# A change to a kernel

A Trainium2 kernel in raw Bass. Each change is traced through the code before it is run; then its result is given, and at the end why.

## The inputs

From the reference program:

~~~python
D_MODEL = 1024
BATCH = 1
SEQ = 256
DEPTH = 2
HGRN_HEADS = 4
HGRN_DIM = 128
HGRN_WIDTH = HGRN_HEADS * HGRN_DIM
RET_HEADS = 4
RET_DIM = 128
RET_WIDTH = RET_HEADS * RET_DIM
SWA_Q_HEADS = 8
SWA_KV_HEADS = 2
SWA_DIM = 64
SWA_Q_WIDTH = SWA_Q_HEADS * SWA_DIM
SWA_KV_WIDTH = SWA_KV_HEADS * SWA_DIM
WINDOW = 128
SWA_BLOCK = 128
N_BRANCHES = 3
CHUNK = 64
ROPE_THETA = 10000.0
N_MEM = 256
X_HEADS = 4
X_DIM = D_MODEL // X_HEADS
PEER_HEADS = 8
PEER_N_KEYS = 128
PEER_N_EXPERTS = PEER_N_KEYS * PEER_N_KEYS
PEER_TOPK = 16
PEER_QDIM = 256
PEER_HALF = PEER_QDIM // 2
PEER_TOK_BLOCK = 128
EPS = 1e-6
NEG_BIG = -1e30
TINY = 1e-30
IN_SIZES = (HGRN_WIDTH,) * 4 + (RET_WIDTH,) * 4 + (SWA_Q_WIDTH, SWA_KV_WIDTH, SWA_KV_WIDTH, N_BRANCHES * D_MODEL)
IN_COLS = int(sum(IN_SIZES))
IN_SPLITS = tuple(int(c) for c in np.cumsum(IN_SIZES)[:-1])
kernel_name = 'hybrid_hgrn2_retnet_swa_peer'
_drawn_inputs = setup_inputs
def setup_inputs(seed: int = 0) -> dict:
    key = jax.random.key(seed)
    ks = jax.random.split(key, 24)
    f32 = jnp.float32
    nrm = lambda k, shape, scale: jax.random.normal(k, shape, f32) * scale
    gain = lambda k, shape: 1.0 + 0.02 * jax.random.normal(k, shape, f32)
    offset = jax.random.randint(ks[2], (BATCH, 1), 0, 4096, dtype=jnp.int32)
    positions = offset + jnp.arange(SEQ, dtype=jnp.int32)[None, :]
    return {
        'x': nrm(ks[0], (BATCH, SEQ, D_MODEL), 1.0),
        'mem': nrm(ks[1], (BATCH, N_MEM, D_MODEL), 1.0),
        'positions': positions,
        'ln_mix': gain(ks[3], (DEPTH, D_MODEL)),
        'w_in': nrm(ks[4], (DEPTH, D_MODEL, IN_COLS), D_MODEL ** -0.5),
        'lb_param': nrm(ks[5], (DEPTH, HGRN_WIDTH), 1.0),
        'hgrn_norm': gain(ks[6], (DEPTH, HGRN_WIDTH)),
        'swa_sinks': nrm(ks[7], (DEPTH, SWA_Q_HEADS), 0.5),
        'w_br_hgrn': nrm(ks[8], (DEPTH, HGRN_WIDTH, D_MODEL), HGRN_WIDTH ** -0.5),
        'w_br_ret': nrm(ks[9], (DEPTH, RET_WIDTH, D_MODEL), RET_WIDTH ** -0.5),
        'w_br_swa': nrm(ks[10], (DEPTH, SWA_Q_WIDTH, D_MODEL), SWA_Q_WIDTH ** -0.5),
        'w_out': nrm(ks[11], (DEPTH, D_MODEL, D_MODEL), D_MODEL ** -0.5),
        'ln_xq': gain(ks[12], (DEPTH, D_MODEL)),
        'ln_xkv': gain(ks[13], (DEPTH, D_MODEL)),
        'w_xq': nrm(ks[14], (DEPTH, D_MODEL, D_MODEL), D_MODEL ** -0.5),
        'w_xk': nrm(ks[15], (DEPTH, D_MODEL, D_MODEL), D_MODEL ** -0.5),
        'w_xv': nrm(ks[16], (DEPTH, D_MODEL, D_MODEL), D_MODEL ** -0.5),
        'w_xo': nrm(ks[17], (DEPTH, D_MODEL, D_MODEL), D_MODEL ** -0.5),
        'ln_ffn': gain(ks[18], (DEPTH, D_MODEL)),
        'peer_wq': nrm(ks[19], (DEPTH, D_MODEL, PEER_HEADS * PEER_QDIM), D_MODEL ** -0.5),
        'peer_keys': nrm(ks[20], (DEPTH, 2, PEER_HEADS, PEER_N_KEYS, PEER_HALF), PEER_HALF ** -0.5),
        'peer_u': nrm(ks[21], (DEPTH, PEER_N_EXPERTS, D_MODEL), D_MODEL ** -0.5),
        'peer_v': nrm(ks[22], (DEPTH, PEER_N_EXPERTS, D_MODEL), PEER_HEADS ** -0.5),
        'ln_final': gain(ks[23], (D_MODEL,)),
    }
def setup_inputs(seed=0):
    import zlib
    import numpy as np
    out = dict(_drawn_inputs(seed))
    spreads = {}
    factors = {'swa_sinks': 4.165, 'ln_xq': 3.651, 'ln_xkv': 3.042, 'ln_final': 2.904}
    for name, (base, spread) in spreads.items():
        noise = np.random.default_rng([zlib.crc32(name.encode()), seed]).standard_normal(out[name].shape)
        drawn = base * np.exp(spread * noise) if base else spread * noise
        out[name] = jnp.asarray(drawn.astype(out[name].dtype))
    for name, factor in factors.items():
        out[name] = (out[name] * factor).astype(out[name].dtype)
    return out
~~~

## The kernel

This version passes the check below. Parts that the changes do not touch are left out, as marked.

~~~python
from contextlib import ExitStack
import numpy as np
import concourse.bass as bass
from concourse import mybir
ALU = mybir.AluOpType
ACT = mybir.ActivationFunctionType
AX = mybir.AxisListType
F32 = mybir.dt.float32
F32R = mybir.dt.float32r
BF16 = mybir.dt.bfloat16
I32 = mybir.dt.int32
U32 = mybir.dt.uint32
# ... lines 13 to 15 left out
T = 256
NT = T // P
# ... lines 18 to 21 left out
HEADS = 4
SWA_DIM = 64
# ... lines 24 to 61 left out
HALF, QUARTER = 64, 32
LEVELS = (0, 1, 2, 4, 8, 16, 32, 64, 128)
def lay_constants():
# ... lines 65 to 86 left out
    level = np.zeros((P, 6, HALF // 2), np.int32)
    for i, m in enumerate(LEVELS[1:7]):
        n = max(2 * m, QUARTER)
        early = s % n
        late = np.arange(n)[np.arange(n) // m % 2 == 1][None, :]
        level[:, i, 0:n // 2] = (early // (2 * m) == late // (2 * m)) & ((early // m) % 2 == 0)
# ... lines 93 to 100 left out
def build(nc, a):
    ctx = ExitStack()
    with ctx:
# ... lines 104 to 106 left out
        def sem(name):
            if name not in sems:
                sems[name] = ctx.enter_context(nc.semaphore(name))
            return sems[name]
# ... lines 111 to 143 left out
        def part(at, *shape, dt=F32, of=arena):
            n = int(np.prod(shape)) // (2 if dt is BF16 else 1)
            v = of[:, at:at + n]
            if of is arena and dt is not F32:
                v = v.bitcast(dt)
            if len(shape) == 1:
                return v
            names = "abcd"[:len(shape)]
            return v.rearrange(f"p ({' '.join(names)}) -> p {' '.join(names)}",
                               **{k: n for k, n in zip(names, shape)})
# ... lines 154 to 158 left out
        rg = part(5632, HEADS, T)
        rgs = part(6656, HEADS, T)
        hf = part(7680, HEADS, T)
        hq = part(8704, HEADS, T)
        hi = part(9728, NT, 512)
        hg = part(10752, HEADS, T)
        wqk = part(11776, 5, T)
        wv = part(14336, NT, P)
        gates = part(14592, 24, T)
        sv_cols = part(20480, T)
        decay = part(20736, HEADS, 3 * P)
        st_own = part(3072, HEADS * NT, P)
        st_across = part(4096, HEADS, P)
        level_mask = part(22272, 6, HALF // 2, dt=I32)
        window = part(23168, 3 * P)
        cosb = part(23552, 2, T)
        sinb = part(24064, 2, T)
        ang = part(2304, T)
        red = part(2816, T)
        posi = part(2816, T, dt=I32)
        rot = part(24576, 2, P)
        rrms = rq
        wp = st
        wpt = part(0, 4, 3 * P)
        cum = part(4608, 4 * T)
        kin = part(5632, 4 * T)
        hgs = rgs
        qin = part(13056, 4 * T)
        left = part(0, 4 * T)
# ... lines 188 to 193 stand in the diff
        h = part(16640, KC, T)
        xq = part(0, KC, T)
        xp = part(2048, 8, N_MEM)
        xpt = part(4096, XH, 2, T)
        mem = part(24832, KC, N_MEM)
        kT = part(11776, KC, N_MEM)
        xv = part(18688, NT, D)
        keys = part(20736, 2 * PH, NK)
        actv = part(0, AHEAD, T)
        kscore = part(10240, 2, NT, SLOTS, NK)
        pq = part(14336, 2 * SLOTS, T)
        cand = part(16640, PH, CANDS)
        candw = part(17536, PH, CANDS)
        hot = part(18688, P, TOPK)
        place = part(20736, 3, P)
        cidx = part(21760, PH, TOPK, dt=U32)
        cij = part(21888, 2, P, dt=U32)
        cbest = part(22272, NT, PH, TOPK)
        gsum = part(22528, NT, PH)
        work = part(22784, NT, SLOTS, NK)
        best = part(23808, NT, PH, 2, TOPK)
        idx = part(24320, NT, PH, 2, TOPK, dt=U32)
        sel = part(22784, NT, 3, P)
        col2 = part(26624, T)
        w_head_r = part(26880, T, of=arena_r)
        one1 = part(5120, 2, BATCH, P, of=o_r)
        one2 = part(24576, 2, BATCH, 2, P, of=arena_r)
        stage = part(1024, 2, NK, CHUNK, of=o_f)
        gate_tiles = part(1024, 2, CHUNKS, GB, CHUNK, of=o_f)
        y_rows = part(0, NT, D)
        product = part(24576, T)
        low_half = part(24832, 2, T)
        gfin = part(25344, D)
        lbp = part(P, DEPTH, HEADS)
        branch_r = [part(0, 3, HEADS, T, of=o_r), part(3072, 3, HEADS, T, of=o_r)]
        mn_r = [part(0, KC, N_MEM, of=o_r), part(2048, KC, N_MEM, of=o_r)]
        xo_r = mn_r
        wide_r = part(0, 2, KC, T, of=o_r)
        u_r = [part(0, KC, T, of=o_r), part(2048, KC, T, of=o_r)]
        v_r = [part(6144, KC, T, of=arena_r), part(8192, KC, T, of=arena_r)]
        hr = [h_r[:, 0], h_r[:, 1]]
        gated_r = [part(0, 2, T, of=o_r), part(512, 2, T, of=o_r)]
        bank = ctx.enter_context(nc.psum_tensor("banks", [P, 8, 512], F32))
        four = bank[:, 0:4, :]
        rinv_p = bank[:, 7, 0:T]
        fold = bank[:, 7, 0:T]
        turn = bank[:, 7, T:2 * T]
        posf = bank[:, 6, 0:T]
        red_p = bank[:, 6, T:2 * T]
        best_p = bank[:, 2, 0:2 * P].rearrange("p (h s k) -> p h s k", h=PH, s=2)
        idx_p = bank[:, 2, 2 * P:4 * P].rearrange("p (h s k) -> p h s k", h=PH, s=2)
        place_p = bank[:, 3, 0:3 * P].rearrange("p (n k) -> p n k", n=3)
        iota_p = bank[:, 3, 3 * P:3 * P + TOPK]
        top_p = bank[:, 3, 3 * P + TOPK:3 * P + 2 * TOPK]
        def pair_of(b):
            return bank[:, b, :].rearrange("p (c t) -> p c t", c=2)
        mixed_2 = part(1024, 2, T)
        mixed = [mixed_2 if s == 2 else bank[:, s, :].rearrange("p (c t) -> p c t", c=2) for s in range(SLOTS)]
        mixed_end = [bank[:, 7 if s == 2 else s, :].rearrange("p (c t) -> p c t", c=2) for s in range(SLOTS)]
        def pview(b, banks, pattern, **k):
# ... lines 254 to 262 stand in the diff
        def row_sum(t):
            return bank[:, 2 * t:2 * t + 2, :].rearrange("p b n -> p (b n)")
        def wide_out(n):
            return bank[:, 4 + n % 2, :].rearrange("p (u t) -> p u t", u=2)
        def table_out(parity):
            return pview(6 - 4 * parity, 2, "p (t u b) -> p t u b", t=BATCH, u=2)
        def batches_of(q):
            n = BATCHES // MIXED
            return range(min(n, q * n // (WOVEN - 1)), min(n, (q + 1) * n // (WOVEN - 1)))
        def bc(ap, axis, n):
            s = list(ap.shape)
            s.insert(axis, n)
            return ap.unsqueeze(axis).to_broadcast(s)
        def loaded(eng, g, s):
            eng.wait_ge(sem(f"slot{s}_loaded"), (g + 1) * 16)
        def used(eng, g, s):
            eng.wait_ge(sem(f"slot{s}_used"), g + 2)
        block = ctx.enter_context(nc.Block())
        @block.sync
        def _(sp):
            sp.dma_start(lbp, a["lb"]).then_inc(sem("lb_loaded"), 16)
            sp.dma_start(smalls[:, :, :], a["small"]).then_inc(sem("small_loaded"), 16)
            def load(g, s):
                sp.dma_start(ring[:, s, :], a["stream"][bass.ds(g * SLOTS + s, 1)].rearrange("a p n -> (a p) n")
                             ).then_inc(sem(f"slot{s}_loaded"), 16)
            load(0, 0)
            for k in range(0, KC, 2):
                sp.dma_start(x[:, k:k + 2, :], a["x"][:, k:k + 2, :]).then_inc(sem(f"x{k}_loaded"), 16)
            load(0, 1)
            for dst, src in ((freq[:, :], a["c_freq"]), (ident[:, :], a["c_ident"]), (iota_f[:, :], a["c_iota"])):
# ... lines 293 to 341 left out
            for n in range(2 * NT):
                sp.wait_ge(sem("final"), n + 1)
                cols = slice(n % 2 * 512, n % 2 * 512 + 512)
                sp.dma_start(a["out"][bass.ds(n // 2, 1), :, cols].rearrange("a p d -> (a p) d"), y_rows[:, n // 2, cols]
# ... lines 346 to 349 left out
        def _(pool):
            def low_part(g, s):
                pool.wait_ge(sem(f"high{s}"), g + 1)
                pool.tensor_tensor(w_lo[:, s, :], ring[:, s, :], w_hi[:, s, :], ALU.subtract
# ... lines 354 to 359 left out
        def _(pe):
            pe.wait_ge(sem("setup_dve"), 1)
            for n in range(24):
                pe.matmul(bank[:, 1, :], zeros[:, :], bc(zeros[:, :], 1, 4), start=True, stop=True)
# ... lines 364 to 386 left out
            for l in range(DEPTH):
                def ev(name, n=1, per=1):
                    pe.wait_ge(sem(name), l * per + n)
# ... lines 390 to 477 left out
                def weighted(values, scores, out0):
                    for hd in range(HEADS):
                        o = pview(out0, 2, "p (h t) -> p h t", h=HEADS)[:, hd, :]
# ... lines 481 to 503 left out
                def window_scores(r):
                    for j in range(2):
                        for t, cols in enumerate((slice(0, P), slice(P, 3 * P))):
                            for half in range(2):
                                p0 = half * SWA_DIM
                                q = wqk[p0:p0 + SWA_DIM, 2 * r + j, t * P:(t + 1) * P]
                                k = wqk[p0:p0 + SWA_DIM, 4, 0:(t + 1) * P]
                                m = pe.matmul(bank[:, 2 * j + half, cols], q, k, start=True, stop=True)
# ... lines 512 to 518 left out
                def window_values(r):
                    ev("win_turned_out", r + 1, 2)
                    for j in range(2):
                        for n, (v, cols) in enumerate(((0, slice(0, P)), (0, slice(P, T)), (1, slice(P, T)))):
                            for half in range(2):
                                p0 = half * SWA_DIM
                                m = pe.matmul(bank[p0:p0 + SWA_DIM, 6 + r, j * T:(j + 1) * T][:, cols],
                                              wv[:, v, p0:p0 + SWA_DIM], wpt[:, 2 * j + half, n * P:(n + 1) * P],
                                              start=(n < 2), stop=(n != 1))
                    m.then_inc(sem("win_summed"), 1)
                ev("ret_rooted")
                ev("sv_out")
                window_scores(0)
                token_group(G_HI, T_HI, hr)
                ev("ret_out")
                if l == 0:
                    rms_sums(square, KC, sem("mem_squared"), 1, bank[:, 6, 0:T]).then_inc(sem("mem_summed"), 1)
                feature_tile(G_HG, 0, T_HG, hr)
                window_turn(0)
                for s in range(1, SLOTS):
                    feature_tile(G_HG, s, T_HG + s, hr)
                if l == 0:
                    pe.wait_ge(sem("mem_rooted"), 1)
                window_values(0)
                window_scores(1)
                group(G_GATE, T_GATE, feature_tile, hr)
                for s in (0, 1):
                    feature_tile(G_GATE + 1, s, T_GATE + 4 + s, hr)
                feature_tile(G_GATE + 1, 2, T_GATE + 6, hr)
                window_turn(1)
                feature_tile(G_GATE + 1, 3, T_GATE + 7, hr)
                window_values(1)
                def level_own():
                    ev("level_ready", 1, 9)
# ... lines 553 to 559 stand in the diff
                    ev("level_ready", i + 1, 9)
                    lt, rt = operands[i % 2]
                    for j in range(HEADS * NT):
                        for rows in level_rows(i):
                            cols = slice(j * P + rows.start, j * P + rows.stop)
                            late = rt[:, cols].rearrange("p (b s m) -> p b s m", s=2, m=LEVELS[i])[:, :, 1, :]
                            m = pe.matmul(late_scores(i)[rows, j], lt[:, cols], late, start=True, stop=True)
                    m.then_inc(sem("level_scored"), 1)
                def level_halves():
                    ev("level_ready", 8, 9)
                    lt, rt = operands[1]
                    for j in range(HEADS * NT):
                        p0 = j % 2 * HALF
                        m = pe.matmul(bank[p0:p0 + HALF, 3, j // 2 * HALF:(j // 2 + 1) * HALF], lt[:, j * P:j * P + HALF],
                                      rt[:, j * P + HALF:(j + 1) * P], start=True, stop=True)
                    m.then_inc(sem("level_scored"), 1)
                def level_across():
                    ev("level_ready", 9, 9)
                    for hd in range(HEADS):
                        m = pe.matmul(bank[:, 2, hd * P:(hd + 1) * P], left[:, hd * T:hd * T + P],
                                      right[:, hd * T + P:(hd + 1) * T], start=True, stop=True)
                    m.then_inc(sem("level_scored"), 1)
                level_own()
                for q in range(12):
                    feature_tile(G_GATE + 2 + q // SLOTS, q % SLOTS, T_GATE + 8 + q, hr)
                    if q % 3:
                        i = q // 3 * 2 + q % 3
                        if i < 7:
                            level(i)
                        elif i == 7:
# ... lines 590 to 609 left out
                rms_sums(span.rearrange("p (h t) -> p h t", h=HEADS), HEADS, sem("hgrn_squared"), l + 1, bank[:, 2, 0:T]
# ... lines 611 to 728 left out
                for b in range(4):
                    pe.matmul(bank[:, b, :], zeros[:, :], bc(zeros[:, :], 1, 4), start=True, stop=True)
# ... lines 731 to 765 left out
        def _(act):
            def high_part(g, s):
                loaded(act, g, s)
                act.activation(w_hi[:, s, :], ring[:, s, :], ACT.Copy).then_inc(sem(f"high{s}"), 1)
# ... lines 770 to 782 left out
            def unscaled_high(b, gain):
                for k in (2 * b, 2 * b + 1):
                    act.activation(u_r[0][:, k, :], x[:, k, :], ACT.Copy, scale=gain[:, k:k + 1]).then_inc(sem("u_high"), 1)
# ... lines 786 to 799 left out
            for l in range(DEPTH):
                def ev(name, n=1, per=1):
                    act.wait_ge(sem(name), l * per + n)
# ... lines 803 to 807 left out
                def parts(src, dst, made, at, per, done):
                    ev(made, at, per)
                    act.activation(dst, src, ACT.Copy).then_inc(sem(done), 1)
# ... lines 811 to 824 left out
                def evac(g, s, dst):
                    used(act, l * GROUPS + g, s)
                    act.activation(dst, tile_out(s).rearrange("p (a t) -> p a t", a=dst.shape[1]), ACT.Copy
                                   ).then_inc(sem("bank_free"), 1)
                    high_part(l * GROUPS + g + 1, s)
                def evac_low(g, s, dst):
                    used(act, l * GROUPS + g, s)
                    act.activation(dst, wide_out(s)[:, 1:2, :], ACT.Copy).then_inc(sem("low_out"), 1)
# ... lines 833 to 844 left out
                def token_half(t, g, n, dst):
# ... lines 846 to 849 left out
                    act.activation(dst(t), bank[:, 4 + t, :], ACT.Copy).then_inc(sem("bank_free"), 1)
# ... lines 851 to 873 left out
                ro = pview(6, 2, "p (h t) -> p h t", h=HEADS)
                act.activation(rtmp, ro, ACT.Square).then_inc(sem("ret_squared"), 1)
                ev("sv_turned")
                act.activation(wv, bank[:, 3, 0:2 * P].rearrange("p (t n) -> p t n", t=NT), ACT.Copy).then_inc(sem("sv_out"), 1)
                evac_group(G_HF, by_feature(hf))
                ev("ret_normsum")
                act.activation(rrms, pview(0, 2, "p (h t) -> p h t", h=HEADS), ACT.Sqrt, bias=eps[:, :],
                               scale=1.0 / P).then_inc(sem("ret_rooted"), 1)
                evac_group(G_HQ, by_feature(hq))
                def window_exp(half, heads=range(4)):
                    ev("win_max", half + 1, 2)
                    for j in heads:
                        for t, (c0, c1) in enumerate(((0, P), (P, 3 * P))):
                            c = j * 2 + t
                            act.activation(wp[:, j, c0:c1], wp[:, j, c0:c1], ACT.Exp, bias=negm[:, c:c + 1],
# ... lines 889 to 891 left out
                def window_turned(half):
                    ev("win_turned", half + 1, 2)
                    act.activation(wpt, bank[:, 0:4, 0:3 * P], ACT.Copy).then_inc(sem("win_turned_out"), 1)
                def window_out(r):
                    ev("win_summed", r + 1, 2)
                    act.activation(branch_r[0][:, 1, 2 * r:2 * r + 2, :],
                                   bank[:, 6 + r, :].rearrange("p (h t) -> p h t", h=2), ACT.Copy
                                   ).then_inc(sem("branch_high"), 1)
                if l == 0:
                    act.wait_ge(sem("mem_loaded"), 16)
                    act.activation(square, mem, ACT.Square).then_inc(sem("mem_squared"), 1)
                parts(rrms, branch_r[0][:, 0, :, :], "ret_out", 1, 1, "branch_high")
                def gate_out(q):
                    evac(G_GATE + q // SLOTS, q % SLOTS, gates[:, q:q + 1, :])
                split_next(G_HI, 0)
                window_exp(0)
                split_next(G_HI, 1)
                token_half(0, G_HI, P_HI, lambda t: hi[:, t, :])
                split_next(G_HI, 2)
                token_half(1, G_HI, P_HI, lambda t: hi[:, t, :])
                copied(T_HI)
                for n, (dst, src, scale) in enumerate(((cum, hf, 1.0), (kin, hf, -1.0), (qin, hq, 1.0))):
                    act.activation(dst, src.rearrange("p h t -> p (h t)"), ACT.Sigmoid, scale=scale
                                   ).then_inc(sem("hgrn_sig"), 1)
                if l == 0:
                    act.wait_ge(sem("mem_summed"), 1)
                    act.activation(minv[:, :], bank[:, 6, 0:T], ACT.Sqrt, bias=eps[:, :], scale=1.0 / D
                                   ).then_inc(sem("mem_rooted"), 1)
                window_turned(0)
                evac_group(G_HG, by_feature(hg))
                window_out(0)
                ev("forget")
                act.activation(cum, cum, ACT.Ln).then_inc(sem("log_forget"), 1)
                gate_out(0)
                window_exp(1, (0, 1))
                gate_out(1)
                window_exp(1, (2, 3))
                for q in range(2, 6):
# ... lines 930 to 942 stand in the diff
                    if q % 3 != 2:
                        level_exp(q // 3 * 2 + 1 + q % 3)
                    gate_out(8 + q)
                copied(T_BR[0])
                def scores_across():
                    ev("level_scored", 9, 9)
                    act.activation(st_across, bank[:, 2, :].rearrange("p (h t) -> p h t", h=HEADS), ACT.Copy
                                   ).then_inc(sem("cross_out"), 1)
                def gates_on(g0, n):
                    return act.activation(gates[:, g0:g0 + n, :], gates[:, g0:g0 + n, :], ACT.Sigmoid)
                gates_on(GATES_OF[0], KC).then_inc(sem("gates_ready"), 1)
                scores_across()
                gates_on(GATES_OF[1], KC).then_inc(sem("gates_ready"), 1)
                split_next(G_BR0, 0)
                act.activation(hgs, hg, ACT.Sigmoid).then_inc(sem("hgrn_sig"), 1)
                split_next(G_BR0, 1)
                gates_on(GATES_OF[2], SLOTS)
                split_next(G_BR0, 2)
                split_next(G_BR0, 3)
                ev("hgrn_summed")
                act.activation(span.rearrange("p (h t) -> p h t", h=HEADS), ro, ACT.Square
                               ).then_inc(sem("hgrn_squared"), 1)
                for s in range(SLOTS):
                    evac(G_LATE, s, gates[:, GATES_OF[2] + SLOTS + s:GATES_OF[2] + SLOTS + s + 1, :])
                copied(T_LATE + SLOTS)
                gates_on(GATES_OF[2] + SLOTS, SLOTS).then_inc(sem("gates_ready"), 1)
                ev("hgrn_normsum")
                act.activation(rinv[:, :], bank[:, 2, 0:T], ACT.Sqrt, bias=eps[:, :], scale=1.0 / 512
                               ).then_inc(sem("hgrn_rooted"), 1)
                split_next(G_BR1, 0)
# ... lines 973 to 1015 left out
                for hd in range(XH):
                    ev("x_turned", hd + 1, XH)
                    act.activation(xpt[:, hd], bank[:, hd, :].rearrange("p (c t) -> p c t", c=2), ACT.Copy
# ... lines 1019 to 1024 left out
                for i in range(2):
                    for s in range(SLOTS):
# ... lines 1027 to 1029 left out
                        act.activation(v_r[0][:, k, :], x[:, k, :], ACT.Copy, scale=small[:, gains["ffn"] + k:gains["ffn"] + k + 1]
# ... lines 1031 to 1036 left out
                def scores_out(i, r):
                    act.wait_ge(sem("keys_scored"), l * 4 + i * 2 + r + 1)
                    act.wait_ge(sem("keys_read"), l * 4 + i * 2 + r + 1)
                    act.activation(kscore[:, r], bank[:, 2 * r:2 * r + 2, :].rearrange("p t (k n) -> p t k n", k=SLOTS),
                                   ACT.Copy).then_inc(sem("keys_out"), 1)
# ... lines 1042 to 1066 left out
                for t in range(NT):
                    ev("sel_turned", t + 1, 2)
                    act.activation(w_head_r[:, t * P:(t + 1) * P], bank[:, t, 2 * P:3 * P], ACT.Copy)
                    act.activation(col2[:, t * P:(t + 1) * P], bank[:, t, P:2 * P], ACT.Copy
# ... lines 1071 to 1073 left out
                def spread_out(j, parity, chunk, at):
                    act.wait_ge(sem("spread"), l * BATCHES + j + 3)
                    act.activation(chunk[:, :, at:at + BATCH], table_out(parity).rearrange("p t u b -> p u b t")[:, 0], ACT.Copy
# ... lines 1077 to 1098 left out
                def gated_high(m, parity):
                    act.wait_ge(sem("multiplied"), l * NK + m + 1)
                    act.activation(gated_r[0][:, parity, :], product, ACT.Copy
                                   ).then_inc(sem("gated_high"), 1)
                def up_low(i, r):
                    used(act, l * GROUPS + G_MAIN + i, 2 * r)
                    act.activation(low_half[:, r, :], wide_out(r)[:, 1, :], ACT.Copy).then_inc(sem("up_low"), 1)
# ... lines 1106 to 1136 left out
                def y_out(t, half):
                    act.activation(y_rows[:, t, half * 512:(half + 1) * 512], bank[:, 2 * t + half, :], ACT.Copy
# ... lines 1139 to 1167 left out
        def _(dve):
            chained = [0]
            def link(ins):
                chained[0] += 1
                ins.then_inc(sem("setup_chain"), 1)
                dve.wait_ge(sem("setup_chain"), chained[0])
# ... lines 1174 to 1181 left out
            for d in range(DEPTH):
                link(dve.tensor_tensor(lower_all[:, d, :], lbp[:, d, :], top, ALU.subtract))
# ... lines 1184 to 1186 left out
            for d in range(1, DEPTH):
                link(dve.tensor_tensor(top, top, lbp[:, d, :], ALU.add))
# ... lines 1189 to 1192 left out
            for d in range(1, DEPTH):
                link(dve.tensor_tensor(lower_all[:, d, :], lower_all[:, d - 1, :], lbp[:, d, :], ALU.add))
            for d in range(DEPTH):
                link(dve.tensor_tensor(lower_all[:, d, :], lower_all[:, d, :], lbp[:, 0, :], ALU.subtract))
            def low_whole(g, s):
                dve.wait_ge(sem(f"high{s}"), g + 1)
                dve.tensor_tensor(w_lo[:, s, :], ring[:, s, :], w_hi[:, s, :], ALU.subtract).then_inc(sem(f"low{s}"), 1)
            def unscaled_low(k, gain, at):
                dve.wait_ge(sem("u_high"), at + k + 1)
                dve.scalar_tensor_tensor(u_r[1][:, k, :], x[:, k, :], gain[:, k:k + 1], u_r[0][:, k, :],
                                         ALU.mult, ALU.subtract).then_inc(sem("u_ready"), 1)
# ... lines 1204 to 1210 left out
            def fold_pair(l, b):
# ... lines 1212 to 1215 left out
                dve.tensor_tensor(o, o, square[:, 2 * b:2 * b + 2, :], ALU.add).then_inc(sem("folded"), 1)
# ... lines 1217 to 1224 left out
            for l in range(DEPTH):
                def link(ins):
                    chained[0] += 1
                    ins.then_inc(sem("chain"), 1)
                    dve.wait_ge(sem("chain"), chained[0])
                def ev(name, n=1, per=1):
                    dve.wait_ge(sem(name), l * per + n)
# ... lines 1232 to 1235 left out
                def low_of(dst, src, hi, high, at, per, done):
                    ev(high, at, per)
                    dve.tensor_tensor(dst, src, hi, ALU.subtract).then_inc(sem(done), 1)
                link(dve.tensor_copy(low[:, :], lower_all[:, bass.ds(l, 1), :].rearrange("p a n -> p (a n)")))
                link(dve.tensor_scalar(oml[:, :], low[:, :], -1.0, 1.0, ALU.mult, ALU.add))
# ... lines 1241 to 1247 left out
                def angle(n, dst, quarter):
                    link(dve.tensor_scalar(turn, ang, 1 / two_pi, quarter, ALU.mult, ALU.add))
                    link(dve.tensor_scalar(turn, turn, magic, None, ALU.add))
                    link(dve.tensor_scalar(turn, turn, magic, None, ALU.subtract))
                    link(dve.scalar_tensor_tensor(red, turn, -c1, ang, ALU.mult, ALU.add))
                    link(dve.scalar_tensor_tensor(red, turn, -c2, red, ALU.mult, ALU.add))
                    link(dve.scalar_tensor_tensor(red, turn, -c3, red, ALU.mult, ALU.add))
                    link(dve.tensor_scalar(red_p, red, quarter * two_pi, pi, ALU.add, ALU.min))
# ... lines 1256 to 1295 left out
                def rope(dst, rotated, n, tiles):
                    link(dve.tensor_tensor(rotated, rotated, bc(sinb[:, n, :], 1, tiles), ALU.mult))
                    link(dve.tensor_tensor(dst, dst, bc(cosb[:, n, :], 1, tiles), ALU.mult))
                    return dve.tensor_tensor(dst, dst, rotated, ALU.add)
# ... lines 1300 to 1302 left out
                link(rope(rq, pview(0, 2, "p (h t) -> p h t", h=HEADS), 0, HEADS))
                ev("ret_rotated", 2, 2)
                rope(rk, pview(2, 2, "p (h t) -> p h t", h=HEADS), 0, HEADS).then_inc(sem("ret_roped"), 1)
# ... lines 1306 to 1317 left out
                rope(wqk, pview(0, 3, "p (h t) -> p h t", h=6)[:, 0:5, :], 1, 5).then_inc(sem("win_roped"), 1)
                ev("ret_rooted")
                link(dve.reciprocal(rrms, rrms))
                link(dve.tensor_tensor(rrms, rrms, pview(6, 2, "p (h t) -> p h t", h=HEADS), ALU.mult))
# ... lines 1322 to 1328 left out
                def window_softmax(half, between=None):
                    ev("win_scored", half + 1, 2)
                    link(dve.scalar_tensor_tensor(wp, bank[:, 0:4, 0:3 * P], SWA_DIM ** -0.5, bc(window, 1, 4),
                                                  ALU.mult, ALU.add))
                    link(dve.tensor_reduce(mx2[:, :, 0], wp[:, :, 0:P], AX.X, ALU.max))
                    link(dve.tensor_reduce(mx2[:, :, 1], wp[:, :, P:3 * P], AX.X, ALU.max))
                    sk = bc(sink[:, half * 4:half * 4 + 4], 2, 2)
                    link(dve.tensor_tensor(mx2, mx2, sk, ALU.max))
                    link(dve.tensor_tensor(esink[:, :].rearrange("p (j t) -> p j t", t=2), sk, mx2, ALU.subtract))
                    dve.tensor_scalar(negm[:, :], mx[:, :], -1.0, None, ALU.mult).then_inc(sem("win_max"), 1)
                    if between:
                        between()
                    ev("win_exp", 9 * (half + 1), 18)
                    link(dve.tensor_tensor(rsum[:, :], rsum[:, :], esink[:, :], ALU.add))
                    link(dve.reciprocal(rsum[:, :], rsum[:, :]))
                    rs2 = rsum[:, :].rearrange("p (j t) -> p j t", t=2)
                    link(dve.tensor_tensor(wp[:, :, 0:P], wp[:, :, 0:P], bc(rs2[:, :, 0], 2, P), ALU.mult))
                    dve.tensor_tensor(wp[:, :, P:3 * P], wp[:, :, P:3 * P], bc(rs2[:, :, 1], 2, 2 * P), ALU.mult
                                      ).then_inc(sem("win_probs"), 1)
                window_softmax(0, retained_low)
                ev("hgrn_sig", 3, 4)
                c3d = cum.rearrange("p (h t) -> p h t", h=HEADS)
                k3d = kin.rearrange("p (h t) -> p h t", h=HEADS)
                for hd in range(HEADS):
                    dve.tensor_scalar(c3d[:, hd, :], c3d[:, hd, :], oml[:, hd:hd + 1], low[:, hd:hd + 1],
                                      ALU.mult, ALU.add)
                    link(dve.tensor_scalar(k3d[:, hd, :], k3d[:, hd, :], oml[:, hd:hd + 1], None, ALU.mult))
                link(dve.tensor_scalar(cum, cum, TINY, None, ALU.max))
                link(dve.scalar_tensor_tensor(qin, hq.rearrange("p h t -> p (h t)"), P ** -0.5, qin, ALU.mult, ALU.mult))
                link(dve.tensor_scalar(small_f, cum, 2.0 ** -40, 2.0 ** 60, ALU.is_lt, ALU.mult))
                dve.scalar_tensor_tensor(cum, small_f, 1.0, cum, ALU.max, ALU.mult).then_inc(sem("forget"), 1)
                dve.sem_inc(sem("level_ready"), 1)
                def log_sums():
                    ev("log_forget")
                    link(dve.scalar_tensor_tensor(cum, small_f, float(-60 * np.log(2.0) / 2.0 ** 60), cum,
                                                  ALU.mult, ALU.add))
# ... lines 1365 to 1378 stand in the diff
                        return ins
                    settle()
                    if i == 7:
                        crossed = bank[:, 3, 0:4 * HALF].rearrange("p (j t) -> p j t", j=HEADS)
                        for n in range(2):
                            ins = dve.tensor_copy(st_own[0:HALF, n::2, HALF:P], crossed[n * HALF:(n + 1) * HALF])
                        return ins
                    m = LEVELS[i]
                    for rows in level_rows(i):
                        late = st_own[rows, :, rows].rearrange("p j (b s m) -> p j b s m", s=2, m=m)[:, :, :, 1, :]
                        mask = level_mask[rows, i - 1, 0:(rows.stop - rows.start) // 2]
                        ins = dve.copy_predicated(late, bc(mask.rearrange("p (b m) -> p b m", m=m), 1, HEADS * NT),
                                                  late_scores(i)[rows])
                    return ins
                def first_span():
                    window_low(0)
                    log_sums()
                    span_of(1)
                if l == 0:
# ... lines 1398 to 1404 stand in the diff
                        continue
# ... lines 1406 to 1418 stand in the diff
                dve.sem_inc(sem("hgrn_scores"), 1)
                def low_mixed(s):
                    low_of(hr[1][:, 2 * s:2 * s + 2, :], mixed_end[s], hr[0][:, 2 * s:2 * s + 2, :],
                           "mixed_high", s + 1, SLOTS, "mixed_low")
                def gate_branch(b, tiles=range(SLOTS)):
                    g0 = GATES_OF[b]
                    ev("gates_ready", b + 1, 3)
                    for s in tiles:
                        used(dve, l * GROUPS + G_BR[b], s)
                        y = bank[:, 4 + s % 2, :].rearrange("p (j t) -> p j t", j=2)
                        g = gates[:, g0 + 2 * s:g0 + 2 * s + 2, :]
                        o = mixed[s]
                        if b == 0:
                            dve.tensor_tensor(o, y, g, ALU.mult).then_inc(sem("bank_free"), 1)
                        else:
                            dve.tensor_tensor(g, y, g, ALU.mult).then_inc(sem("bank_free"), 1)
                            out_of_banks(T_BR[b] + s + 1)
                            if b == 2:
                                dve.wait_ge(sem("mixed_ready"), l * 2 * SLOTS + s + 1)
                            dve.tensor_tensor(mixed_end[s], mixed_end[s] if b == 2 else o, g, ALU.add).then_inc(sem("mixed_ready"), 1)
                            if b == 2 and s:
                                low_mixed(s - 1)
                gate_branch(0)
                ev("hgrn_sig", 4, 4)
                link(dve.tensor_tensor(hgs, hgs, hg, ALU.mult))
                for hd in range(HEADS):
                    ins = dve.tensor_scalar(hgs[:, hd, :], hgs[:, hd, :], hgain[:, hd:hd + 1], None, ALU.mult)
                link(ins)
                ev("hgrn_squared")
                summed = pview(6, 2, "p (h t) -> p h t", h=HEADS)
# ... lines 1449 to 1455 left out
                dve.tensor_tensor(hgo, summed, bc(rinv[:, :], 1, HEADS), ALU.mult).then_inc(sem("hgrn_out"), 1)
# ... lines 1457 to 1462 left out
                def fold_tile(n, k):
# ... lines 1464 to 1466 left out
                    dve.tensor_tensor(fold if k < KC - 1 else square[:, 0, :], fold, square[:, k, :], ALU.add
                                      ).then_inc(sem("tile_added" if k < KC - 1 else "tiles_folded"), 1)
                settle()
                def add_wide(g, k):
                    used(dve, l * GROUPS + g + k // SLOTS, k % SLOTS)
                    o = x[:, k, :]
                    link(dve.tensor_tensor(o, o, wide_out(k)[:, 1], ALU.add))
                    dve.tensor_tensor(o, o, tile_out(k), ALU.add).then_inc(sem("bank_free"), 1)
# ... lines 1475 to 1482 left out
                def add_low(n, dst):
                    ev("low_out", n + 1, 2 * KC)
                    k = n % KC
                    dve.tensor_tensor(dst[:, k, :], tile_out(k), dst[:, k, :], ALU.add).then_inc(sem("bank_free"), 1)
# ... lines 1487 to 1510 left out
                dve.tensor_tensor(xp, xp, bc(rsum[:, :], 2, N_MEM), ALU.mult).then_inc(sem("x_probs"), 1)
# ... lines 1512 to 1516 left out
                def unscaled_query(k):
                    ev("v_high", k + 1, KC)
                    dve.scalar_tensor_tensor(v_r[1][:, k, :], x[:, k, :], gain["ffn"][:, k:k + 1], v_r[0][:, k, :],
                                             ALU.mult, ALU.subtract).then_inc(sem("v_ready"), 1)
# ... lines 1521 to 1566 left out
                for t in range(NT):
                    dve.tensor_copy(idx_p, idx[:, t])
                    link(dve.tensor_copy(best_p, best[:, t]))
                    for c0, i0, i1, j1 in ((0, 0, HEAD, TOPK), (HEAD * TOPK, HEAD, TOPK, HEAD)):
                        ins = dve.tensor_tensor(
                            cand[:, :, c0:c0 + (i1 - i0) * j1].rearrange("p h (i j) -> p h i j", j=j1),
                            bc(best_p[:, :, 0, i0:i1], 3, j1), bc(best[:, t, :, 1, 0:j1], 2, i1 - i0), ALU.add)
# ... lines 1574 to 1577 left out
                    dve.tensor_tensor(cbest[:, t], cbest[:, t], bc(top, 2, TOPK), ALU.subtract
# ... lines 1579 to 1585 left out
                    link(dve.scalar_tensor_tensor(place[:, 0, :], place_p[:, 1, :], float(HEAD - TOPK), place[:, 2, :],
                                                  ALU.add, ALU.max))
                    link(dve.tensor_scalar(place_p[:, 2, :], place[:, 0, :], float(HEAD), float(HEAD * (TOPK - HEAD)),
                                           ALU.mult, ALU.add))
                    link(dve.scalar_tensor_tensor(place[:, 1, :], place[:, 0, :], float(TOPK), place_p[:, 2, :],
                                                  ALU.mult, ALU.min))
                    link(dve.tensor_tensor(place[:, 1, :], place_p[:, 0, :], place[:, 1, :], ALU.subtract))
                    for side in range(2):
                        link(dve.tensor_tensor(hot, bc(place[:, side, :], 2, TOPK), bc(iota_p, 1, P), ALU.is_equal))
                        hot4 = hot.rearrange("p (h k) i -> p h k i", h=PH)
                        link(dve.tensor_tensor(hot4, hot4, bc(idx_p[:, :, side, :], 2, TOPK), ALU.mult))
                        link(dve.tensor_reduce(sel[:, t, side, :], hot, AX.X, ALU.add))
                        if t == NT - 1:
                            if side == 0:
                                ev("cand_exp")
                                link(dve.tensor_reduce(gsum, cbest, AX.X, ALU.add))
                                link(dve.reciprocal(top_p, gsum.rearrange("p t h -> p (t h)")))
                            dve.tensor_tensor(sel[:, side, 2, :].rearrange("p (h k) -> p h k", h=PH), cbest[:, side],
                                              bc(top_p[:, side * PH:(side + 1) * PH], 2, TOPK), ALU.mult).then_inc(sem("selected"), 1)
                def one_hots(i, j, parity):
                    dve.wait_ge(sem("spread"), l * BATCHES + i * (BATCHES // MIXED) + j + 1)
                    dve.tensor_tensor(one1[:, parity], bc(iota_f[:, :], 1, BATCH),
                                      bc(bank[:, bass.ds(i, 1), j * BATCH:(j + 1) * BATCH].rearrange("p a t -> p (a t)"), 2, P),
                                      ALU.is_equal)
                    for t in range(BATCH):
                        at = bass.ds(i * P + j * BATCH + t, 1)
                        ins = dve.scalar_tensor_tensor(one2[:, parity, t], bc(iota_f[:, :], 1, 2), col2[:, at],
# ... lines 1613 to 1617 left out
                def spread_out(i, j, parity):
# ... lines 1619 to 1622 left out
                    dve.tensor_tensor(chunk, chunk, table[:, 1], ALU.add).then_inc(sem("spread_free"), 1)
                def low_part(g, s):
                    dve.wait_ge(sem(f"high{s}"), l * GROUPS + g + 1)
                    dve.tensor_tensor(w_lo[:, s, :], ring[:, s, :], w_hi[:, s, :], ALU.subtract
                                      ).then_inc(sem(f"low{s}"), 1)
                settle()
                for i in range(MIXED):
# ... lines 1630 to 1633 left out
                    dve.tensor_tensor(w_rest, w_whole, w_head_r[:, at], ALU.subtract)
# ... lines 1635 to 1651 left out
                def gated_low(m, parity):
                    dve.wait_ge(sem("gated_high"), l * NK + m + 1)
                    dve.tensor_tensor(gated_r[1][:, parity, :], product, gated_r[0][:, parity, :],
                                      ALU.subtract).then_inc(sem("gated"), 1)
# ... lines 1656 to 1662 left out
                def add_up(n, r):
                    dve.wait_ge(sem("up_low"), l * (NK - AHEAD) + n + 1)
                    dve.tensor_tensor(tile_out(r), tile_out(r), low_half[:, r, :], ALU.add).then_inc(sem("up_whole"), 1)
# ... lines 1666 to 1699 left out
                if l + 1 == DEPTH:
                    dve.wait_ge(sem("gfin_loaded"), 16)
                    for t in range(NT):
                        dve.wait_ge(sem("row_rooted"), t + 1)
                        link(dve.reciprocal(mx[:, t:t + 1], mx[:, t:t + 1]))
                        for half in range(2):
                            cols = slice(half * 512, half * 512 + 512)
                            dve.scalar_tensor_tensor(y_rows[:, t, cols], bank[:, 2 * t + half, :], mx[:, t:t + 1], gfin[:, cols],
# ... lines 1708 to 1715 left out
                def add_y(b):
                    ev("y_turned", b + 1, 4)
                    o = x[:, 2 * b:2 * b + 2, :]
                    dve.tensor_tensor(o, o, bank[:, 4 + b, :].rearrange("p (c t) -> p c t", c=2), ALU.add
# ... lines 1720 to 1731 left out
def kernel(x, mem, positions, ln_mix, w_in, lb_param, hgrn_norm, swa_sinks, w_br_hgrn, w_br_ret, w_br_swa, w_out,
# ... lines 1733 to 1739 left out
    def tiles(w):
        rows, cols = w.shape
        return w.reshape(rows // P, P, cols // P, P).transpose(2, 1, 0, 3).reshape(cols // P, P, -1)
# ... lines 1743 to 1755 left out
        for g, part in ((G_RQ, rq), (G_RK, rk), (G_RG, rg), (G_SQ, sq[:, pair]), (G_HF, hf), (G_HQ, hq),
                        (G_HG, hg), (G_GATE, gl[:, :late]), (G_LATE, gl[:, late:]), (G_XK, w_xk[l]), (G_OUT, w_out[l]),
                        (G_XQ, w_xq[l]), (G_XO, w_xo[l]), (G_WQ, peer_wq[l])):
            put(g, tiles(np.asarray(part)))
        for g, part in ((G_RV, rv), (G_HI, hi), (G_XV, w_xv[l])):
            put(g, token_tiles(np.asarray(part)))
        for s, part in enumerate((sv, sk, sk, sk)):
            put(G_SKV, tiles(part), s)
        for b, part in enumerate((w_br_ret[l], np.asarray(w_br_swa[l])[pair], w_br_hgrn[l])):
# ... lines 1765 to 1797 left out
~~~

## The check

Each version is built for the chip and then run in the instruction-level simulator with its race detector on. The run must end, and the outputs must be finite and agree with the reference within bounds. A version can fail by a data race, a semaphore race, a deadlock, NaN or inf, wrong values, a read of memory that it has not written, or a refusal by the build. The simulator fills memory that was never written with NaN and refuses most reads of bytes that still belong to an earlier tile.

## Change 1, to the kernel above

~~~diff
--- before.py
+++ after.py
@@ -188,6 +188,7 @@
         right = part(1024, 4 * T)
         operands = ((left, right), (part(7680, 4 * T), part(8704, 4 * T)))
         span = part(2048, 4 * T)
+        ends = part(11776, T)
         small_f = part(8704, 4 * T)
         hgo = part(2048, HEADS, T)
         square = part(14592, KC, T)
@@ -254,9 +255,11 @@
             return bank[:, b:b + banks, :].rearrange("p b n -> p (b n)").rearrange(pattern, **k)
         def tile_out(n):
             return bank[:, 4 + n % 2, 0:T]
+        cum_p = pview(0, 2, "p n -> p n")
+        span_p = pview(6, 2, "p n -> p n")
         def late_scores(i):
-            n = max(2 * LEVELS[i], QUARTER)
-            return bank[:, 2 + i % 2, 0:4 * n].rearrange("p (j b m) -> p j b m", j=HEADS * NT, m=LEVELS[i])
+            n, c0 = max(2 * LEVELS[i], QUARTER), i % 2 * 256
+            return bank[:, 2, c0:c0 + 4 * n].rearrange("p (j b m) -> p j b m", j=HEADS * NT, m=LEVELS[i])
         def level_rows(i):
             n = max(2 * LEVELS[i], QUARTER)
             return [slice(p0, p0 + n) for p0 in range(0, P, n)]
@@ -553,7 +556,7 @@
                     for j in range(HEADS * NT):
                         for p0 in (0, HALF):
                             cols = slice(j * P + p0, j * P + p0 + HALF)
-                            m = pe.matmul(bank[p0:p0 + HALF, 0, j * HALF:(j + 1) * HALF], kin[:, cols], qin[:, cols],
+                            m = pe.matmul(bank[p0:p0 + HALF, 3, j * HALF:(j + 1) * HALF], kin[:, cols], qin[:, cols],
                                           start=True, stop=True)
                     m.then_inc(sem("level_scored"), 1)
                 def level(i):
@@ -930,13 +933,17 @@
                     gate_out(q)
                 window_turned(1)
                 gate_out(6)
+                ev("span_ready", 1, 8)
+                ev("win_turned_out", 2, 2)
+                act.activation(cum_p.rearrange("p (b s) -> p b s", s=2)[:, :, 0], cum.rearrange("p (b s) -> p b s", s=2)[:, :, 0],
+                               ACT.Copy).then_inc(sem("cum_kept"), 1)
                 gate_out(7)
                 window_out(1)
                 def level_exp(i):
                     m = LEVELS[i]
                     ev("span_ready", i, 8)
-                    c = cum.rearrange("p (b s m) -> p b s m", s=2, m=m)
-                    d = span.rearrange("p (b s m) -> p b s m", s=2, m=m)
+                    c = (cum if i == 1 else cum_p).rearrange("p (b s m) -> p b s m", s=2, m=m)
+                    d = (span if i == 1 else span_p).rearrange("p (b s m) -> p b s m", s=2, m=m)
                     act.activation(d[:, :, 0, :], d[:, :, 0, :], ACT.Exp).then_inc(sem("level_exp"), 1)
                     act.activation(d[:, :, 1, :], c[:, :, 1, :], ACT.Exp).then_inc(sem("level_exp"), 1)
                 for q in range(12):
@@ -1365,14 +1372,21 @@
                 def halves(v, m):
                     return v.rearrange("p (b s m) -> p b s m", s=2, m=m)
                 def span_of(m):
-                    c = halves(cum, m)
-                    dve.tensor_tensor(halves(span, m)[:, :, 0, :], bc(c[:, :, 0, m - 1], 2, m), c[:, :, 0, :],
-                                      ALU.subtract).then_inc(sem("span_ready"), 1)
+                    c = halves(cum if m == 1 else cum_p, m)
+                    if m > 1:
+                        link(dve.tensor_copy(ends[:, 0:2 * T // m], c[:, :, 0, m - 1]))
+                    end = c[:, :, 0, 0] if m == 1 else ends[:, 0:2 * T // m]
+                    dve.tensor_tensor(halves(span if m == 1 else span_p, m)[:, :, 0, :], bc(end, 2, m),
+                                      c[:, :, 0, :], ALU.subtract).then_inc(sem("span_ready"), 1)
+                def sums_of(m):
+                    c = halves(cum if m == 1 else cum_p, m)
+                    end = c[:, :, 0, 0] if m == 1 else ends[:, 0:2 * T // m]
+                    link(dve.tensor_tensor(halves(cum_p, m)[:, :, 1, :], c[:, :, 1, :], bc(end, 2, m), ALU.add))
                 def take_level(i):
                     ev("level_scored", i + 1, 9)
                     if i == 0:
                         dve.memset(st_own[HALF:P, :, 0:HALF], 0.0)
-                        own = bank[:, 0, :].rearrange("p (j t) -> p j t", j=HEADS * NT)
+                        own = bank[:, 3, :].rearrange("p (j t) -> p j t", j=HEADS * NT)
                         for p0 in (0, HALF):
                             rows = slice(p0, p0 + HALF)
                             ins = dve.tensor_tensor(st_own[rows, :, rows], own[rows], bc(ident[rows, rows], 1, HEADS * NT), ALU.mult)
@@ -1398,7 +1412,11 @@
                     dve.wait_ge(sem("mem_rooted"), 1)
                     link(dve.reciprocal(minv[:, :], minv[:, :]))
                 window_softmax(1, first_span)
+                ev("win_turned_out", 2, 2)
+                sums_of(1)
                 window_low(1)
+                ev("cum_kept")
+                span_of(2)
                 link(take_level(0))
                 for i, m in enumerate(LEVELS):
                     if i == 0:
@@ -1406,13 +1424,12 @@
                     ev("level_scored", max(i - 1, 1), 9)
                     ev("level_exp", 2 * i, 16)
                     lt, rt = operands[i % 2]
-                    dve.tensor_tensor(halves(lt, m)[:, :, 0, :], halves(kin, m)[:, :, 0, :],
-                                      halves(span, m)[:, :, 0, :], ALU.mult)
-                    dve.tensor_tensor(halves(rt, m)[:, :, 1, :], halves(qin, m)[:, :, 1, :],
-                                      halves(span, m)[:, :, 1, :], ALU.mult).then_inc(sem("level_ready"), 1)
-                    if i < 8:
-                        c = halves(cum, m)
-                        link(dve.tensor_tensor(c[:, :, 1, :], c[:, :, 1, :], bc(c[:, :, 0, m - 1], 2, m), ALU.add))
+                    d = halves(span if i == 1 else span_p, m)
+                    dve.tensor_tensor(halves(lt, m)[:, :, 0, :], halves(kin, m)[:, :, 0, :], d[:, :, 0, :], ALU.mult)
+                    dve.tensor_tensor(halves(rt, m)[:, :, 1, :], halves(qin, m)[:, :, 1, :], d[:, :, 1, :], ALU.mult
+                                      ).then_inc(sem("level_ready"), 1)
+                    if 1 < i < 8:
+                        sums_of(m)
                         span_of(2 * m)
                     if i > 1:
                         link(take_level(i - 1))
~~~

### Trace

1. The hunks, in order.
 - `ends = part(11776, T)`: new name, 256 fp32 words of SBUF arena, 11776..12031.
 - `cum_p = pview(0, 2, ...)` is banks 0 and 1 and `span_p = pview(6, 2, ...)` is banks 6 and 7, 1024 fp32 each. `late_scores(i)` moves from bank `2 + i % 2`, column 0, to bank 2, column `i % 2 * 256`.
 - `level_own` writes bank 3 instead of bank 0.
 - ACT, between `gate_out(6)` and `gate_out(7)`: waits on `span_ready` 1 and `win_turned_out` 2, copies even elements of `cum` to `cum_p`, and increments `cum_kept`. `level_exp` uses SBUF for i == 1, PSUM after.
 - DVE: `span_of` goes through `ends`, `sums_of` is new, and `take_level(0)` reads bank 3.
 - DVE before the loop: wait `win_turned_out` 2, `sums_of(1)`, `window_low(1)`, wait `cum_kept`, `span_of(2)`.
 - Loop: products read `d`; `sums_of(m)` and `span_of(2 * m)` run for 1 < i < 8.

2. `ends` overlays `wqk` (11776..13055). Is `wqk` still read? Its printed PE readers are in `window_scores`, whose second call precedes `win_scored` 2. DVE passes that wait inside `window_softmax(1, first_span)`, before `span_of(2)`. `qin` begins at 13056. Size: `c[:, :, 0, m - 1]` has 1024/(2m) = 512/m elements, and `2 * T // m` = 512/m: 256 at m = 2, 4 at m = 128. It fits, and the `link` on the copy orders its readers.

3. Operand legality. `sums_of(m)` reads one PSUM tensor and `ends`. `span_of` reads `ends` and `cum_p`; the products read `kin` or `qin` and `span_p`. For m = 1, both inputs are the SBUF `cum`. No instruction has two PSUM tensor inputs, and writes are fp32, as the Trainium skill's PSUM page asks. GpSimd touches none of these.

4. Values. In the group [0,1,2,3], ACT puts c0 and c2 at the even places, `sums_of(1)` puts c1+c0 and c3+c2 at the odd ones. `span_of(2)` takes place 1 as end, and `sums_of(2)` at i = 2 adds it to places 2 and 3. At i = 7, m = 64, `sums_of(64)` and `span_of(128)` run; i = 8 does neither. The scan is right.

5. Counts. `span_ready` is incremented for m = 1, 2, 4, 8, 16, 32, 64, 128: eight, matching the per-layer 8. ACT's new wait for 1 is met by `span_of(1)` in `first_span`, which needs `log_forget`, and ACT issues that before `gate_out(0)`. `win_turned_out` 2 comes from `window_turned(1)`, earlier in ACT's own queue. `window_out(1)` depends on PE's `window_values(1)`, not on DVE's new work, so `window_low(1)` can proceed. No cycle appears.

6. Free banks. `win_turned_out` 2 marks the read of banks 0 to 3 as finished, and PE passes it in `window_values(1)` before `level_own`. Bank 7 is read by `window_out(1)` and presumably by `window_low(1)`, whose body is left out. `span_of(2)` follows it on DVE. Printed PE tiles in the level stretch use `tile_out`, banks 4 and 5. `level_halves` (bank 3) runs on `level_ready` 8, after `take_level(0)`. `level_across` (bank 2) runs on 9, after the linked `take_level(6)`.

7. Is ACT's copy into `cum_p` ordered with `sums_of(1)`? ACT:
 `ev("win_turned_out", 2, 2)` then `act.activation(cum_p...[:, :, 0], ...).then_inc(sem("cum_kept"), 1)`.
 DVE:
 `ev("win_turned_out", 2, 2)` then `sums_of(1)`, writing `halves(cum_p, 1)[:, :, 1, :]`.
 Both write banks 0 and 1 in all four quadrants, ACT the even words and DVE the odd ones. DVE's `ev("cum_kept")` comes only after `sums_of(1)` and `window_low(1)`.
 Could `window_low(1)` help? It also follows `sums_of(1)`.
 In the other direction, ACT's waits are `span_ready` 1, incremented before `sums_of(1)`, and `win_turned_out`, its own. Neither says that `sums_of(1)` has completed. No semaphore orders the pair. The addresses are disjoint, but the PSUM page says two engines on one bank and quadrant collide even at different addresses, and that colliding writes are mostly dropped. Its rule is to guard by bank × quadrant. This pair breaks it.

8. Must the two overlap in time? ACT first does `gate_out(6)` and the `high_part` inside `evac`, which waits for a load, while DVE may start at once. On one schedule DVE finishes first. On another they meet, for example if DVE resumes late. The absence of ordering is certain, the overlap depends on timing.

9. Late scores. The loop at i = 3: the `rt` product increments `level_ready` to 4, and PE's `level(3)` waits on `ev("level_ready", i + 1, 9)`, that is 4. It then writes `late_scores(3)`: n = 32, bank 2, columns 256..383. After `sums_of(4)` and `span_of(8)`, DVE runs `take_level(2)`, whose wait is `level_scored` 3, and reads `late_scores(2)` in bank 2, columns 0..127. PE needs nothing from `take_level(2)`, so its writes and DVE's reads on one bank and the same quadrants are unordered. The former `2 + i % 2` kept them in banks 2 and 3.
 First trip, i = 1: no `take_level` follows the increment, and `take_level(0)` is linked and reads bank 3. Trip i = 2: `level(2)` writes columns 0..127 while `take_level(1)` may read 256..383. Trip i = 6: n = 64, `level(6)` writes 0..255 while `take_level(5)` reads 256..383. Trip i = 7: `level_halves` is in bank 3, so it is clear. Five trips, i = 2 to 6, carry the conflict. Columns never overlap, and `start=True` clears only bits of groups that do not accumulate, so values alone would survive.

10. ACT against DVE on `cum_p` and `span_p` inside the loop: `span_of` increments `span_ready` on its write, ACT then touches banks 0, 1, 6 and 7, and DVE meanwhile reads only bank 2 in `take_level`. The next products and `sums_of` follow `ev("level_exp", 2 * i, 16)`, which covers both activations. These are ordered.

11. Weighing: space, counts, arithmetic and operands close. Two bank conflicts remain. The first met is the unordered ACT and DVE writes into banks 0 and 1 (step 7); next is PE writing bank 2 while DVE reads it on trips 2 to 6 (step 9). Both are missing orderings on every schedule, even where the timing might spare one. The forecast is a PSUM bank conflict reported as a data race.

Verdict before the run: it fails with a data race (chance of passing: 17 in 100).

### Result

The version failed with a data race.

~~~text
PsumBankConflict: PSUM bank conflict (core 0): Activation WRITE(banks) and the earlier DVE WRITE(banks) both use PSUM bank 0, partitions 0-31, and nothing orders them: the earlier instruction is DVE instruction #141 and engine Activation is only synchronized with DVE instructions through #140.
Prior Instruction I-15373 : DVE TensorTensor wait:S[win_turned_out]>=2 out=[dt.float32@banks_set+1:[[4096, 128], [2, 512]]] in=[dt.float32@arena_set+4609:[[27392, 128], [2, 512]], dt.float32@arena_set+4608:[[27392, 128], [2, 512]]] op=AluOpType.add  update:S[chain]++1
Current Instruction I-12489 : ACT Activation wait:S[win_turned_out]>=2 out=[dt.float32@banks_set:[[4096, 128], [2, 512]]] in=[dt.float32@arena_set+4608:[[27392, 128], [2, 512]], 0, 1, 0] func=ActivationFunctionType.Copy  update:S[cum_kept]++1
~~~

## Trying a fix

Step 7 found this fault: DVE #141, the TensorTensor in `sums_of(1)`, and ACT's Activation into `cum_p` both write bank 0, with ACT synchronized only through DVE #140. The repair moves `ev("cum_kept")` ahead of `sums_of(1)`. Step 9 names a second conflict; restoring `2 + i % 2` in `late_scores` mends it.

~~~diff
--- before.py
+++ after.py
@@ -259,6 +259,6 @@
         span_p = pview(6, 2, "p n -> p n")
         def late_scores(i):
-            n, c0 = max(2 * LEVELS[i], QUARTER), i % 2 * 256
-            return bank[:, 2, c0:c0 + 4 * n].rearrange("p (j b m) -> p j b m", j=HEADS * NT, m=LEVELS[i])
+            n = max(2 * LEVELS[i], QUARTER)
+            return bank[:, 2 + i % 2, 0:4 * n].rearrange("p (j b m) -> p j b m", j=HEADS * NT, m=LEVELS[i])
         def level_rows(i):
             n = max(2 * LEVELS[i], QUARTER)
@@ -1414,7 +1414,7 @@
                 window_softmax(1, first_span)
                 ev("win_turned_out", 2, 2)
+                ev("cum_kept")
                 sums_of(1)
                 window_low(1)
-                ev("cum_kept")
                 span_of(2)
                 link(take_level(0))
~~~

`cum_kept` now orders ACT's copy before DVE's sums, and ACT reaches it without later DVE work, so no cycle arises. Alternate late scores use banks 3 and 2 again. `level(1)` may reuse bank 3, since `level_ready` 2 follows the linked `take_level(0)`; each later reuse waits likewise. The main remaining risk is a left-out reader or writer of banks 0, 1, 6 or 7, especially the products after the level stretch. Counts and space do not change. Chance of passing: 84 in 100.

The patched version passed the check.

The run confirms that the patched version passes; it was not run on a chip. The patch cures the fault: ACT's copy now completes before `sums_of(1)`. It gives up the overlap of `sums_of(1)` with that copy, and the packing of late scores into bank 2. No run tested the `late_scores` hunk alone, so its need rests on the code. DVE's own `ev("win_turned_out", 2, 2)` is now covered by `cum_kept`.

## Why change 1 failed

The deciding rule is in the Trainium skill's PSUM page: two engines must be ordered per bank and quadrant, even at disjoint addresses. Before the change, the running sums stayed in the SBUF `cum`, which DVE alone updated at this point, and neighbouring late scores lay in different banks.

A chip would be harmed when the two writes overlap: the page measures a `PSUM_COLLISION` error and mostly dropped writes. How often they would overlap here was not run.

The trace in hindsight. Step 7 decided it: the message names the two writes that it found unordered. Recounted for step 9: `level_ready` is 4 at i = 3, the columns 0..127, 256..383 and 0..255 hold, and trips 2 to 6 are five. Its second fault was not reached by the failing run. The patched version does not have it: `2 + i % 2` puts neighbouring levels in banks 2 and 3, and the linked `take_level(i - 1)` precedes the next product. Step 6 rested on the left-out bodies of `window_low` and `feature_tile`; step 8's timing is a guess no run shows.

To carry over. When a change splits the filling of a PSUM region between two engines, or packs alternating buffers into one bank, look for a wait ordering every cross-engine pair on that bank and quadrant; interleaved or disjoint columns do not help. A wait both engines share, or one placed after the second write, does not order them.
